# A change to a kernel

A Trainium2 kernel in Tile. Each change is traced through the code before it is run; then its result is given, and at the end why.

## The inputs

From the reference program:

~~~python
D_MODEL = 1024
BATCH = 1
SEQ = 256
DEPTH = 2
CTX_LEN = 256
GRID_W = 64
HEAD_DIM = 64
NA_HEADS = 6
NA_WIN_H = 8
NA_WIN_W = 16
NA_QBLK_W = 16
NA_KBLK_W = NA_QBLK_W + NA_WIN_W
SW_HEADS = 6
SW_KV_HEADS = 2
SW_WINDOW = 128
SW_BLOCK = 128
CONV_DIM = 256
CONV_WIDTH = 31
D_FF = 2816
ROPE_BASE = 10000.0
EPS = 1e-6
NEG_INF = -1e30
N_BRANCH = 3
N_MOD = 9
A_DIM = NA_HEADS * HEAD_DIM
B_Q_DIM = SW_HEADS * HEAD_DIM
B_KV_DIM = SW_KV_HEADS * HEAD_DIM
IN_DIM = 3 * A_DIM + B_Q_DIM + 2 * B_KV_DIM + 2 * CONV_DIM + N_BRANCH * D_MODEL
SPLIT_POINTS = (A_DIM, 2 * A_DIM, 3 * A_DIM, 3 * A_DIM + B_Q_DIM,
                3 * A_DIM + B_Q_DIM + B_KV_DIM, 3 * A_DIM + B_Q_DIM + 2 * B_KV_DIM,
                3 * A_DIM + B_Q_DIM + 2 * B_KV_DIM + 2 * CONV_DIM)
kernel_name = 'hybrid_natten_swa_conformer_prefix_dit_block'
_drawn_inputs = setup_inputs
def setup_inputs(seed: int = 0) -> dict:
    key = jax.random.key(seed)
    ks = jax.random.split(key, 32)
    f32 = jnp.float32
    D = D_MODEL
    nrm = lambda k, shape, fan_in: jax.random.normal(k, shape, f32) * fan_in ** -0.5
    small = lambda k, shape, s: jax.random.normal(k, shape, f32) * s
    return {
        'x': jax.random.normal(ks[0], (BATCH, SEQ, D), f32),
        'c': jax.random.normal(ks[1], (BATCH, D), f32),
        'ctx': jax.random.normal(ks[2], (BATCH, CTX_LEN, D), f32),
        'c_ctx': jax.random.normal(ks[3], (D,), f32),
        'w_ada': nrm(ks[4], (DEPTH, D, N_MOD * D), D),
        'b_ada': small(ks[5], (DEPTH, N_MOD * D), 0.02),
        'norm_g': 1.0 + small(ks[6], (DEPTH, 3, D), 0.05),
        'w_ffn1_gu': nrm(ks[7], (DEPTH, D, 2 * D_FF), D),
        'w_ffn1_down': nrm(ks[8], (DEPTH, D_FF, D), D_FF),
        'w_ffn2_gu': nrm(ks[9], (DEPTH, D, 2 * D_FF), D),
        'w_ffn2_down': nrm(ks[10], (DEPTH, D_FF, D), D_FF),
        'w_in': nrm(ks[11], (DEPTH, D, IN_DIM), D),
        'b_gate': small(ks[12], (DEPTH, N_BRANCH * D), 0.02),
        'na_rpb': small(ks[13], (DEPTH, NA_HEADS, 2 * NA_WIN_H - 1, 2 * NA_WIN_W - 1), 0.1),
        'sw_sink': small(ks[14], (DEPTH, SW_HEADS), 0.5),
        'conv_dw_w': nrm(ks[15], (DEPTH, CONV_WIDTH, CONV_DIM), CONV_WIDTH),
        'conv_dw_b': small(ks[16], (DEPTH, CONV_DIM), 0.02),
        'conv_ln_g': 1.0 + small(ks[17], (DEPTH, CONV_DIM), 0.05),
        'conv_ln_b': small(ks[18], (DEPTH, CONV_DIM), 0.02),
        'w_out_a': nrm(ks[19], (DEPTH, A_DIM, D), A_DIM),
        'w_out_b': nrm(ks[20], (DEPTH, B_Q_DIM, D), B_Q_DIM),
        'w_out_c': nrm(ks[21], (DEPTH, CONV_DIM, D), CONV_DIM),
        'w_out': nrm(ks[22], (DEPTH, D, D), D),
        'final_g': 1.0 + small(ks[23], (D,), 0.05),
    }
def setup_inputs(seed=0):
    import zlib
    import numpy as np
    out = dict(_drawn_inputs(seed))
    spreads = {}
    factors = {'b_gate': 8.0,
     'na_rpb': 8.0,
     'sw_sink': 8.0,
     'conv_dw_b': 7.482,
     'conv_ln_g': 3.814,
     'conv_ln_b': 8.0}
    for name, (base, spread) in spreads.items():
        noise = np.random.default_rng([zlib.crc32(name.encode()), seed]).standard_normal(out[name].shape)
        drawn = base * np.exp(spread * noise) if base else spread * noise
        out[name] = __import__('jax').numpy.asarray(drawn.astype(out[name].dtype))
    for name, factor in factors.items():
        out[name] = (out[name] * factor).astype(out[name].dtype)
    return out
~~~

## The kernel

This version passes the check below. Parts that the changes do not touch are left out, as marked.

~~~python
from collections import deque
from contextlib import ExitStack
from itertools import cycle
import numpy as np
import concourse.bass as bass
import concourse.tile as tile
from concourse import mybir
from concourse._compat import with_exitstack
F32 = mybir.dt.float32
F32R = mybir.dt.float32r
AF = mybir.ActivationFunctionType
ALU = mybir.AluOpType
AX = mybir.AxisListType
P = 128
D = 1024
KD = 8
NX = 256
NT = 512
DEPTH = 2
DFF = 2816
KF = 22
GRID_W = 64
WIN_W = 16
HD = 64
CONV_W = 31
CPAD = CONV_W // 2
EPS = 1e-6
NEG = -1e30
NMOD = 9
MT = NMOD * KD
QSCALE = HD ** -0.5
QA, KA, VA, QB, KB, VB, U, GT = 0, 384, 768, 1152, 1536, 1664, 1792, 2304
QB_ORDER = (0, 3, 1, 4, 2, 5)
V_C = 0
V_BADA = V_C + 2 * KD
V_NG = V_BADA + DEPTH * MT
V_FG = V_NG + DEPTH * 3 * KD
V_BG = V_FG + KD
V_CW = V_BG + DEPTH * 24
V_CB = V_CW + DEPTH * 2 * CONV_W
V_LG = V_CB + DEPTH * 2
V_LB = V_LG + DEPTH * 2
V_SK = V_LB + DEPTH * 2
V_N = V_SK + DEPTH * 6
C_COS = 0
C_SIN = C_COS + NX
C_MSW = C_SIN + NX
C_N = C_MSW + 3 * NX
SEG = NX + 2 * CPAD
PH_N = C_N + 2 * 2 * SEG
NQ = NX + 2
WB, WS = 8, 4
W_AHEAD = 3
N_AFTER = 300
N_EARLY = 2
N_WT = DEPTH * (2 * (2 * KF * KD + KD * KF) + 42 * KD + KD * (3 + 3 + 2) + KD * KD)
ADA_W = (KF - 2) * 2 * KD + 6 * KF
ADA_END = (48, 88, 128)
N_ADA = DEPTH * MT - 16
N_SLOTS = 62
LOOKAHEAD = 1
N_TAP = 3
N_TB = 2
N_RAWP = 4
N_WLP = 8
N_WHP = 8
N_YF = 1
N_ROT = 2
N_PF = 4
N_PT = 8
N_POOL = 2
CV_V = (1, 1)
CV_RATE = ((1, 2), (2, 5))
N_FIRST = {0: 4, 1: 7, 2: 5}
@with_exitstack
def dit_block_kernel(ctx, tc, xT, vec, ident_d, const, crow, gfin, rpb, ws, ada0, adaT, out):
    nc = tc.nc
    cpool = ctx.enter_context(tc.tile_pool(name="cpool", bufs=1))
    rawp = ctx.enter_context(tc.tile_pool(name="rawp", bufs=N_RAWP))
    whp = ctx.enter_context(tc.tile_pool(name="whp", bufs=N_WHP))
    wlp = ctx.enter_context(tc.tile_pool(name="wlp", bufs=N_WLP))
    slots = ctx.enter_context(tc.tile_pool(name="slots", bufs=N_SLOTS))
    small = ctx.enter_context(tc.tile_pool(name="small", bufs=8))
    psum = ctx.enter_context(tc.tile_pool(name="psum", bufs=8, space=bass.MemoryType.PSUM))
    plan = []
    uid = [0]
    def nm(s):
        uid[0] += 1
        return f"{s}_{uid[0]}"
    def S(dt=F32, name="s"):
        return slots.tile([P, 2 * NQ], dt, tag="s", name=nm(name))
    def S2(name):
        return S(F32R, name + "h"), S(F32R, name + "l")
    def ring(n, dt, name):
        return cycle([S(dt, name) for _ in range(n)])
    def PS(name="ps"):
        return psum.tile([P, NT], F32, tag="ps", name=nm(name))
    def f32(ap):
        return ap.bitcast(F32)
    def split(hi, lo, src):
        nc.scalar.activation(out=hi, in_=src, func=AF.Copy)
        nc.vector.tensor_tensor(out=lo, in0=src, in1=f32(hi), op=ALU.subtract)
    hx, hc = slice(0, NX), slice(NX, NT)
    half = (hx, hc)
    vt = cpool.tile([P, V_N], F32, name="vt")
    nc.scalar.dma_start(vt[:, :V_BADA], vec[:, :V_BADA])
    nc.scalar.dma_start(vt[:, V_BADA:], vec[:, V_BADA:])
    R = [cpool.tile([P, NT], F32, name=f"R{k}") for k in range(KD)]
    ident = cpool.tile([P, P], F32, name="ident")
    nc.scalar.dma_start(ident, ident_d)
    onesC = cpool.tile([P, P], F32, name="onesC")
    nc.vector.memset(onesC, 1.0 / 256)
    oneD = cpool.tile([P, 1], F32, name="oneD")
    nc.vector.memset(oneD, 1.0 / D)
    eps = cpool.tile([P, 1], F32, name="eps")
    nc.vector.memset(eps, EPS)
    pick = cpool.tile([4, 2], F32, name="pick")
    nc.vector.tensor_tensor(out=pick, in0=ident[:4, 0:2], in1=ident[:4, 2:4], op=ALU.add)
    spare = cpool.tile([P, 1], F32, name="spare")
    junk = cpool.tile([P, NT], F32, name="junk")
    nc.scalar.activation(out=spare, in_=oneD, func=AF.Silu)
    cs = S(name="cs")[:, :KD * 32].rearrange("p (k s) -> p k s", s=32)
    nc.gpsimd.memset(cs, 0.0)
    nc.scalar.activation(
        out=cs[:, :, 0:2], in_=vt[:, V_C:V_C + 2 * KD].rearrange("p (k s) -> p k s", s=2), func=AF.Silu
    )
    def phase():
        return cpool.tile([P, PH_N], F32, tag="phase", name=nm("phase"))
    mod, modA, modG = [], [], []
    for l in range(DEPTH):
        mod.append(cpool.tile([P, MT, 2], F32, name=f"mod{l}"))
        modA.append(cpool.tile([P, 3, KD, 2], F32, name=f"modA{l}"))
        modG.append(cpool.tile([P, 3, KD, 2], F32, name=f"modG{l}"))
    def shift(l, br, k, s):
        return mod[l][:, 3 * br * KD + k, s:s + 1]
    def mod_chunk(l, ch, ks=slice(0, KD)):
        br, what = divmod(ch, 3)
        n = ks.stop - ks.start
        src = mod[l][:, ch * KD + ks.start:ch * KD + ks.stop, :]
        if what == 1:
            tmp = small.tile([P, KD, 2], F32, tag="modt", name=nm("modt"), bufs=1)
            nc.vector.tensor_scalar(out=tmp[:, :n], in0=src, scalar1=1.0, scalar2=None, op0=ALU.add)
            o = V_NG + (l * 3 + br) * KD
            nc.vector.tensor_tensor(
                out=modA[l][:, br, ks], in0=tmp[:, :n],
                in1=vt[:, o + ks.start:o + ks.stop].unsqueeze(2).to_broadcast([P, n, 2]), op=ALU.mult,
            )
        elif what == 2:
            nc.vector.tensor_scalar(
                out=modG[l][:, br], in0=src, scalar1=0.5, scalar2=None, op0=ALU.mult
            )
    sel = cpool.tile([P, 4], F32, name="sel")
    nc.vector.tensor_tensor(
        out=sel.rearrange("p (j s) -> p j s", j=2),
        in0=ident[:, :64].rearrange("p (j q) -> p j q", j=2)[:, :, 0:2],
        in1=ident[:, 64:].rearrange("p (j q) -> p j q", j=2)[:, :, 0:2], op=ALU.add)
    def ada_load(ch, q):
        raws = [S(name="araw") for _ in range(KD // 2)]
        for i, raw in enumerate(raws):
            nc.sync.dma_start(raw[:, :NT], ada0[ch, q, i])
        return raws
    def ada_first(ch, q, raws):
        pa = PS("ada")
        for i, raw in enumerate(raws):
            for h in range(2):
                for j in range(2):
                    o = 2 * h + j
                    nc.tensor.matmul(
                        pa[32 * o:32 * o + 32, :P], cs[:, 2 * i + h, :], raw[:, o * P:(o + 1) * P],
                        start=(i == 0), stop=(i == len(raws) - 1),
# ... lines 171 to 176 left out
        ks = slice(2 * q, 2 * q + 2)
# ... lines 178 to 184 left out
    class Ada:
        def __init__(self):
            self.n = 0
            self.rows = None
        def enter(self, late):
            self.rows = phase()[:, :2 * D].rearrange("p (s k) -> p s k", s=2)
            nc.vector.tensor_copy(self.rows[:, 0, 0:1], late)
            nc.gpsimd.dma_start(self.rows, crow.unsqueeze(0).to_broadcast([P, 2, D]))
            nc.scalar.activation(out=self.rows, in_=self.rows, func=AF.Silu)
        def run(self, n):
            for _ in range(n):
                l, t = divmod(self.n + 16, MT)
                if t % KD == 0:
                    self.acc = small.tile([P, KD, 2, 2], F32, tag="macc", name=nm("macc"), bufs=2)
                raw = rawp.tile([P, D], F32, tag="raw", name=nm("araw"))
# ... lines 200 to 219 left out
    class Stream:
        def __init__(self):
            self.pos = 0
            self.made = 0
            self.ahead = 0
            self.blks = deque()
            self.raws = deque()
            self.loaded = 0
        def load(self):
            raw = rawp.tile([P, WB * P], F32, tag="raw", name=nm("raw"))
            nc.sync.dma_start(raw, ws[self.loaded])
            self.raws.append(raw)
            self.loaded += 1
        def make(self):
            o = self.made % WB * P
            if o == 0:
                if not self.raws:
                    self.load()
                self.raw = self.raws.popleft()
            hi = whp.tile([P, WS * P], F32R, tag="wh", name=nm("wh"))
            lo = wlp.tile([P, WS * P], F32R, tag="wl", name=nm("wl"))
            split(hi, lo, self.raw[:, o:o + WS * P])
            self.made += WS
            self.blks.append((hi, lo))
        def one(self, name, l, r, c):
            i = self.pos
            self.pos += 1
            plan.append((name, l, r, c))
            if i % WS == 0:
                if i:
                    self.blks.popleft()
                while self.made < min(i + (1 + self.ahead) * WS, N_WT):
                    self.make()
            o = (i % WS) * P
            return self.blks[0][0][:, o:o + P], self.blks[0][1][:, o:o + P]
        def col(self, name, l, c, n=KD):
            return [self.one(name, l, k * P, c) for k in range(n)]
        def rows(self, name, l, c, n=KD):
            for k in range(n):
                yield self.one(name, l, k * P, c)
        def wide(self, name, l, r, cs):
            o = (self.pos % WS) * P
            for c in cs:
                self.one(name, l, r, c)
            n = len(cs)
            return self.blks[0][0][:, o:o + n * P], self.blks[0][1][:, o:o + n * P]
    W = Stream()
    def mm3(ps, w, x, start, stop):
        (wh, wl), (xh, xl) = w, x
        nc.tensor.matmul(ps, wh, xh, start=start, stop=False)
        nc.tensor.matmul(ps, wh, xl, start=False, stop=False)
        nc.tensor.matmul(ps, wl, xh, start=False, stop=stop)
    def steps(ps, wts, xs, sl):
        n = len(wts)
        for k in range(n):
            mm3(ps[:, sl], wts[k], (xs[k][0][:, sl], xs[k][1][:, sl]), k == 0, k == n - 1)
            yield
    def gemm(*a):
        for _ in steps(*a):
            pass
    def inv_root(groups, nt, unit):
        pt = PS("sums")
        for t in range(nt):
            for i, g in enumerate(groups):
                nc.tensor.matmul(
                    pt[:, t:t + 1], g[:, t * P:(t + 1) * P], unit, start=i == 0, stop=i == len(groups) - 1
                )
        sd = small.tile([P, 4], F32, tag="sd", name=nm("sd"), bufs=2)
        nc.scalar.activation(out=sd[:, :nt], in_=pt[:, :nt], func=AF.Sqrt, bias=eps)
        nc.vector.reciprocal(out=sd[:, :nt], in_=sd[:, :nt])
        return sd
    def inv_rms(groups, nq, unit, out, new=S):
        nt = nq // P
        sd = inv_root(groups, nt, unit)
        dg = new(name="diag")
        for t in range(nt):
            nc.vector.tensor_scalar(
                out=dg[:, t * P:(t + 1) * P], in0=ident, scalar1=sd[:, t:t + 1], scalar2=256.0,
                op0=ALU.mult, op1=ALU.mult,
            )
        yield
        pb = PS("rstd")
        nc.tensor.matmul(pb[:, :nq], onesC, dg[:, :nq], start=True, stop=True)
        rs = new(name="rs")
        nc.scalar.activation(out=rs[:, :nq], in_=pb[:, :nq], func=AF.Copy)
        out.append(rs)
    class Norm:
        def __init__(self, l, br, sets):
            self.l, self.br, self.sets = l, br, sets
            self.nq = NX * len(sets)
            self.n_first = N_FIRST[len(sets)]
            self.Q = [None] * KD
            self.sq = None
            self.rs = None
            self.H = None
        def square(self, k, eng=None, apart=False):
            full = slice(0, self.nq)
            sq = S(name="sq")
            nc.scalar.activation(out=sq[:, full], in_=R[k][:, full], func=AF.Square)
            if k == 0:
                self.sq = sq
                return
            if apart:
                self.last = sq
                return
            if eng is None:
                eng = nc.vector if k == KD - 1 else nc.gpsimd
            a = self.sq
            eng.tensor_tensor(out=a[:, full], in0=a[:, full], in1=sq[:, full], op=ALU.add)
        def scale(self, k):
            l, br, n = self.l, self.br, len(self.sets)
            qh, ql = S2("q")
            for s in self.sets:
                A = modA[l][:, br, k, s:s + 1]
                q = slice(NQ * s, NQ * s + NX)
                nc.scalar.activation(out=qh[:, q], in_=R[k][:, half[s]], func=AF.Identity, scale=A)
                nc.vector.scalar_tensor_tensor(
                    out=ql[:, q], in0=R[k][:, half[s]], scalar=A, in1=f32(qh[:, q]),
                    op0=ALU.mult, op1=ALU.subtract,
                )
            b = mod[l][:, 3 * br * KD + k, :n].unsqueeze(2).to_broadcast([P, n, 2])
            bh, bl = (t.rearrange("p (s c) -> p s c", c=NQ)[:, :n, NX:] for t in (qh, ql))
            nc.scalar.activation(out=bh, in_=b, func=AF.Copy)
            nc.vector.tensor_tensor(out=bl, in0=b, in1=f32(bh), op=ALU.subtract)
            self.Q[k] = (qh, ql)
        def tile(self, k):
            self.square(k)
            self.scale(k)
        def first(self, fns, n):
            wts = [f() for f in fns[:n]]
            pss = [[PS("f") for _ in self.sets] for _ in wts]
            gen, res = None, []
            at = (2, 3) if len(self.sets) == 2 else (3, 6)
            for k in range(KD):
                if k == at[0]:
                    gen = inv_rms([self.sq], self.nq, oneD, res)
                if k in at:
                    next(gen, None)
                for i, w in enumerate(wts):
                    for s in self.sets:
                        self.on_q(pss[i][s], w, k, s)
            self.rs = res[0]
            self.H = []
            self.hidden(range(4))
            out = [self.parts(p) for p in pss]
            self.hidden(range(4, KD))
            for f in fns[n:]:
                w = f()
                p = [PS("f") for _ in self.sets]
                for k in range(KD):
                    for s in self.sets:
                        self.on_q(p[s], w, k, s)
                out.append(self.parts(p))
            return out
        def on_q(self, ps, w, k, s):
            q = slice(NQ * s, NQ * (s + 1))
            mm3(ps[:, :NQ], w[k], (self.Q[k][0][:, q], self.Q[k][1][:, q]), k == 0, k == KD - 1)
        def parts(self, p):
            out = []
            t = S(name="fs")
            for s in self.sets:
                b = small.tile([P, 1], F32, tag="fb", name=nm("fb"), bufs=16)
                nc.vector.tensor_copy(b, p[s][:, NX:NX + 1])
                sl = half[s]
                nc.vector.tensor_tensor(out=t[:, sl], in0=p[s][:, :NX], in1=self.rs[:, sl], op=ALU.mult)
                out.append((t[:, sl], sl, b))
            return out
        def normed(self, k):
            t = S(name="nt")
            for s in self.sets:
                sl = half[s]
                nc.vector.scalar_tensor_tensor(
                    out=t[:, sl], in0=R[k][:, sl], scalar=modA[self.l][:, self.br, k, s:s + 1], in1=self.rs[:, sl],
                    op0=ALU.mult, op1=ALU.mult,
                )
            return t
        def hidden(self, ks, nts=None):
            l, br = self.l, self.br
            full = slice(0, self.nq)
            for k in ks:
                h, lo = S2("H")
                self.H.append((h, lo))
                if k >= KD - N_POOL:
                    t = S(name="nt")
                    nc.gpsimd.tensor_tensor(out=t[:, full], in0=R[k][:, full], in1=self.rs[:, full], op=ALU.mult)
                    for s in self.sets:
                        nc.scalar.activation(
                            out=t[:, half[s]], in_=t[:, half[s]], func=AF.Identity,
                            bias=shift(l, br, k, s), scale=modA[l][:, br, k, s:s + 1],
                        )
                    split(h[:, full], lo[:, full], t[:, full])
                    continue
                t = nts[k] if nts else self.normed(k)
                for s in self.sets:
                    sl, B = half[s], shift(l, br, k, s)
                    nc.scalar.activation(out=h[:, sl], in_=t[:, sl], func=AF.Identity, bias=B)
                    nc.vector.scalar_tensor_tensor(
                        out=lo[:, sl], in0=t[:, sl], scalar=B, in1=f32(h[:, sl]), op0=ALU.add, op1=ALU.subtract,
                    )
    def traced():
        return len(nc.cur_bb.bb.instructions)
    def in_order(begin, end, n):
        prev = {}
        for j, i in enumerate(list(nc.cur_bb.bb.instructions)[begin:end + n], begin):
            if i.engine in prev:
                tc.add_manual_dep(i, prev[i.engine], mybir.DependencyInfo(
                    mybir.DependencyClass.NoSync, mybir.DependencyReason.DATA), reason="in_order")
            if j < end:
                prev[i.engine] = i.name
    class FirstNorm(Norm):
        def scale(self, k):
            qh, ql = S2("q")
            for s in self.sets:
                A, sl = modA[0][:, 0, k, s:s + 1], half[s]
                nc.scalar.activation(out=qh[:, sl], in_=R[k][:, sl], func=AF.Identity, scale=A)
                nc.vector.scalar_tensor_tensor(
                    out=ql[:, sl], in0=R[k][:, sl], scalar=A, in1=f32(qh[:, sl]),
                    op0=ALU.mult, op1=ALU.subtract,
                )
            self.Q[k] = (qh, ql)
        def first(self, fns, n):
            self.begin = traced()
            return self.blocks(fns)
        def done(self):
            in_order(self.begin, self.end, N_AFTER)
        def blocks(self, fns):
            n = len(fns)
            gens = [f() for f in fns]
            wts, pss, res = [[] for _ in fns], [PS("f") for _ in fns], []
            def load_x(*ks):
                for k in ks:
                    nc.sync.dma_start(R[k], xT[:, k, :])
            def go(gen):
                next(gen, None)
            def weights(k):
                for w, g in zip(wts, gens):
                    w.append(next(g))
            def prod(k, which=range(n)):
                for i in which:
                    mm3(pss[i], wts[i][k], [t[:, :NT] for t in self.Q[k]], k == 0, k == KD - 1)
            raws = []
            for q in range(2):
                raws.append(ada_load(1, q))
                W.load()
                load_x(2 * q, 2 * q + 1)
# ... lines 465 to 468 left out
            for q in range(4):
                k = 2 * q
                if q < 2:
                    raws.append(ada_load(1, q + 2))
                    W.load()
                    load_x(k + 4, k + 5)
                self.scale(k)
                weights(k + 1)
                prod(k)
                self.scale(k + 1)
                self.square(k, nc.vector)
                self.square(k + 1, nc.vector)
                if q == 3:
                    break
                a = ada_first(1, q + 1, raws[q + 1])
                go(a)
                prod(k + 1, [0])
                weights(k + 2)
                go(a)
                prod(k + 1, range(1, n))
            zero = [ada_load(0, q) for q in range(4)]
            W.load()
            W.load()
            norm = inv_rms([self.sq], self.nq, oneD, res)
            z = [ada_first(0, q, raws) for q, raws in enumerate(zero)]
            prod(KD - 1, [0, 1])
            go(z[0])
            go(norm)
            go(z[0])
            go(z[1])
            prod(KD - 1, [2])
            go(z[1])
            b = mod[0][:, :KD, :]
            bb = cpool.tile([P, KD, 4], F32R, name="bb")
            brs = []
            def parts_of(h):
                ks = slice(4 * h, 4 * h + 4)
                split(bb[:, ks, 0:2], bb[:, ks, 2:4], b[:, ks])
            def product_of(h):
                pb = PS("fb")
                for i, w in enumerate(wts):
                    for k in range(4 * h, 4 * h + 4):
                        for j in range(2):
                            nc.tensor.matmul(
                                pb[:4, i * P:(i + 1) * P], bb[:, k, :], w[k][j],
                                start=k == 4 * h and j == 0, stop=k == 4 * h + 3 and j == 1)
                return pb
            def rows_of(pb):
                br = S(name="br")
                nc.scalar.activation(out=br[:4, :n * P], in_=pb[:4, :n * P], func=AF.Copy)
                brs.append(br)
            parts_of(0)
            go(norm)
            self.rs = res[0]
            self.H = []
            prod(KD - 1, [3])
            nts = [self.normed(k) for k in range(3)]
            go(z[2])
            go(z[3])
            pb = product_of(0)
            go(z[2])
            go(z[3])
            parts_of(1)
            rows_of(pb)
            pb = product_of(1)
            for _ in range(N_EARLY):
                W.make()
            self.hidden(range(2), nts)
            rows_of(pb)
            self.hidden([2], nts)
            nts += [self.normed(k) for k in range(3, KD - N_POOL)]
            self.hidden(range(3, KD - N_POOL), nts)
            self.end = traced()
            self.hidden(range(KD - N_POOL, KD))
            pc = PS("fc")
            for i in range(n):
                for h, br in enumerate(brs):
                    nc.tensor.matmul(
                        pc[:, 2 * i:2 * i + 2], br[:4, i * P:(i + 1) * P], pick, start=h == 0, stop=h == 1)
            sb = small.tile([P, 2 * n], F32, tag="sb", name=nm("sb"), bufs=1)
            nc.vector.tensor_copy(sb, pc[:, :2 * n])
            out = []
            for i, ps in enumerate(pss):
                t = S(name="fs")
                nc.vector.tensor_tensor(out=t[:, :NT], in0=ps, in1=self.rs[:, :NT], op=ALU.mult)
                out.append([(t[:, half[s]], half[s], sb[:, 2 * i + s:2 * i + s + 1]) for s in self.sets])
            return out
    def residual(l, br, f, ps, sets):
        for s in sets:
            nc.vector.scalar_tensor_tensor(
                out=R[f][:, half[s]], in0=ps[:, half[s]], scalar=modG[l][:, br, f, s:s + 1], in1=R[f][:, half[s]],
                op0=ALU.mult, op1=ALU.add,
            )
    def project(l, br, name, xs, sets, nxt, bg=lambda f: 0):
        for f in range(KD):
            ps = PS("pr")
            gemm(ps, W.col(name, l, f * P, len(xs)), xs, slice(0, NX * len(sets)))
            residual(l, br, f, ps, sets)
            nxt(f)
            if f == KD - 2:
                nc.scalar.activation(out=spare, in_=R[f][:, 0:1], func=AF.Sqrt, bias=eps, scale=0.0)
            ada.run(bg(f))
    def ffn(l, br, norm, nxt, ada_end=None):
        name = "w_ffn1" if br == 0 else "w_ffn2"
        sets = norm.sets
        full = slice(0, NX * len(sets))
        cols = [c for i in range(KF) for c in (i * P, DFF + i * P)]
        nf = norm.n_first
        todo = cols[nf:]
        if isinstance(norm, FirstNorm):
            pend = norm.first([lambda c=c: W.rows(name + "_gu", l, c) for c in cols[:nf]], nf)
        else:
            pend = norm.first([lambda c=c: W.col(name + "_gu", l, c) for c in cols[:nf]], 3)
        if ada_end:
            ada.enter(mod[l][:, 3 * br * KD, 0:1])
        n0 = ada.n
        def bg(i):
            if not ada_end or i < 2:
                return 0
            at = min(i - 1, KF - 2) * 2 * KD + max(i + 1 - KF, 0) * KF
            return n0 + (ada_end - n0) * min(at, ADA_W) // ADA_W - ada.n
        G = []
        for i in range(KF):
            while len(pend) < 2:
                ps = PS("g")
                gemm(ps, W.col(name + "_gu", l, todo.pop(0)), norm.H, full)
                pend.append([(ps[:, full], full, None)])
            a, b = pend.pop(0), pend.pop(0)
            gh, gl = S2("g")
            g = S(name="g")
            if len(a) < len(b):
                ps, sl, _ = a[0]
                a = [(ps[:, half[s]], half[s], None) for s in sets]
            if len(b) < len(a):
                ps, sl, _ = b[0]
                b = [(ps[:, half[s]], half[s], None) for s in sets]
            for pa, pb in zip(a, b):
                sl = pa[1]
                if pa[2] is None:
                    nc.scalar.activation(out=g[:, sl], in_=pa[0], func=AF.Silu)
                else:
                    t, _, bias = pa
                    nc.scalar.activation(out=g[:, sl], in_=t, func=AF.Silu, bias=bias)
                if pb[2] is None:
                    nc.vector.tensor_tensor(out=g[:, sl], in0=pb[0], in1=g[:, sl], op=ALU.mult)
                else:
                    t, _, bias = pb
                    nc.vector.scalar_tensor_tensor(
                        out=g[:, sl], in0=t, scalar=bias, in1=g[:, sl], op0=ALU.add, op1=ALU.mult)
            split(gh[:, full], gl[:, full], g[:, full])
            G.append((gh, gl))
            ada.run(bg(i))
        if isinstance(norm, FirstNorm):
            norm.done()
        project(l, br, name + "_down", G, sets, nxt, lambda f: bg(KF + f))
    def middle(l, norm, nxt):
        last = l == DEPTH - 1
        full = slice(0, NT)
        qs = hx if last else full
        nst = 1 if last else 2
        sets = [0] if last else [0, 1]
        nu = 2 if last else 3
        def pair(name):
            if not last:
                return S2(name)
            t = S(F32R, name)
            return t[:, hx], t[:, hc]
# ... lines 636 to 642 left out
        def w_in(c):
            return W.col("w_in", l, c)
        cols = [KA + j * P for j in range(3)] + [U + 256, U]
        fb = norm.first([lambda c=c: w_in(c) for c in cols], 3)
        rows = (slice(0, HD), slice(HD, P))
# ... lines 648 to 656 left out
        for s, (pg, pu) in enumerate(zip(fb[3][:nst], fb[4])):
# ... lines 658 to 665 left out
        H = norm.H
        def block(c, sl):
            ps = PS("b")
            for _ in steps(ps, w_in(c), H, sl):
                yield
            return ps
        def now(gen):
            while True:
                try:
                    next(gen)
                except StopIteration as e:
                    return e.value
        pg = now(block(U + 256 + P, qs))
# ... lines 679 to 687 left out
        def after(n, fn):
            due.append([n * (2 if last else 1), fn])
        def tick(n=1):
            for d in due:
                d[0] -= n
            while due and due[0][0] <= 0:
                due.pop(0)[1]()
        def flush():
            while due:
                due.pop(0)[1]()
        yc = []
        def conv():
            accs = [S(name="cacc") for _ in range(2)]
            cw = small.tile([P, 2 * CONV_W], F32, tag="cw", name=nm("cw"), bufs=1)
# ... lines 702 to 704 left out
            def wide(t):
                return t[:, qs].rearrange("p (s t) -> p s t", t=NX)
# ... lines 707 to 721 left out
            def new(name):
                return next(taps)
            def mean():
                pm = PS("cmean")
                for c in range(2):
                    nc.tensor.matmul(pm[:, qs], onesC, accs[c][:, qs], start=c == 0, stop=c == 1)
                for c in range(2):
                    nc.vector.tensor_tensor(out=accs[c][:, qs], in0=accs[c][:, qs], in1=pm[:, qs], op=ALU.subtract)
                    q = new("csq")
                    nc.scalar.activation(out=q[:, qs], in_=accs[c][:, qs], func=AF.Square)
                    sq.append(q)
                after(14, sums)
            def sums():
                gen.append(inv_rms(sq, qs.stop, onesC[:, 0:1], res, new))
                next(gen[0])
                after(14, rest)
# ... lines 738 to 759 left out
        def run(gen, n):
            for _ in range(n):
                if next(gen, "end") == "end":
                    return
# ... lines 764 to 770 left out
        V = [[S(F32R, "v") for _ in range(2)] for _ in range(4)]
# ... lines 772 to 775 left out
        qa, qb, kb = [], [], []
        def query(j):
            ps = yield from block(QA + j * P, qs)
            qh, ql = pair("q")
            nc.scalar.activation(out=qh[:, qs], in_=ps[:, qs], func=AF.Copy, scale=-QSCALE)
            nc.vector.scalar_tensor_tensor(
                out=ql[:, qs], in0=ps[:, qs], scalar=-QSCALE, in1=f32(qh[:, qs]),
                op0=ALU.mult, op1=ALU.subtract)
            qa.append((qh, ql))
        def rope(ps, scale, sl):
            z, t = next(rots), next(rots)
            nc.scalar.activation(out=z[:, sl], in_=ps[:, sl], func=AF.Copy, scale=scale)
            for i in range(4):
                r, o = slice(i * 32, (i + 1) * 32), slice((i ^ 1) * 32, ((i ^ 1) + 1) * 32)
                nc.vector.scalar_tensor_tensor(
                    out=t[r, hx], in0=ps[o, hx], scalar=scale, in1=sinT[r], op0=ALU.mult, op1=ALU.mult)
            nc.gpsimd.tensor_tensor(out=z[:, hx], in0=z[:, hx], in1=cosT, op=ALU.mult)
            nc.gpsimd.tensor_tensor(out=z[:, hx], in0=z[:, hx], in1=t[:, hx], op=ALU.add)
            return z
        def key_b():
            ps = yield from block(KB, full)
            z = rope(ps, 1.0, full)
            kh, kl = S2("kb")
            split(kh[:, full], kl[:, full], z[:, full])
            kb.append((kh, kl))
        def query_b(j):
            ps = PS("qb")
            yield from steps(ps, [W.one("w_in_qb", l, k * P, j) for k in range(KD)], H, qs)
            z = rope(ps, -QSCALE, qs)
            qh, ql = pair("qx")
            split(qh[:, qs], ql[:, qs], z[:, qs])
            qb.append((qh, ql))
        M = [None] * KD
        gates, halves = {}, []
        def gate(b, f):
            pg = yield from block(GT + b * D + f * P, qs)
            if halves:
                g = halves.pop()
            else:
                t = S(name="gate")
                g = t[:, qs]
                if last:
                    halves.append(t[:, hc])
            o = b * KD + f
            nc.scalar.activation(out=g, in_=pg[:, qs], func=AF.Tanh, bias=hb[:, o:o + 1], scale=0.5)
            gates[b, f] = g
# ... lines 822 to 849 left out
        hb = small.tile([P, 24], F32, tag="hb", name=nm("hb"), bufs=2)
        o = V_BG + l * 24
        nc.vector.tensor_scalar(out=hb, in0=vt[:, o:o + 24], scalar1=0.5, scalar2=None, op0=ALU.mult)
        nsink = small.tile([P, 6], F32, tag="nsink", name=nm("nsink"), bufs=2)
        o = V_SK + l * 6
        nc.vector.tensor_scalar(out=nsink, in0=vt[:, o:o + 6], scalar1=-1.0, scalar2=None, op0=ALU.mult)
        class Pair:
            def __init__(self, kind, j):
                self.kind, self.j = kind, j
                self.tb = None
                self.pf = {}
                self.p = [{} for _ in range(2)]
            def bias(self):
                if self.kind or self.tb is not None:
                    return
                self.tb = []
                for s in range(2):
                    t = next(tbs)
                    v = t[:, :6 * GRID_W]
                    nc.scalar.dma_start(v, rpb[l, 2 * self.j + s])
                    nc.scalar.activation(out=v, in_=v, func=AF.Copy, scale=-1.0)
                    self.tb.append(t)
            def qk(self, u):
# ... lines 873 to 875 left out
                if u < 2:
                    jobs = [(slice(0, NT), slice(u * P, (u + 1) * P), full)]
                else:
                    jobs = [(half[i], slice(NX + i * P, NX + (i + 1) * P), hc) for i in range(2)]
                for o, c, k in jobs:
                    for i, (a, b) in enumerate(((qh, kh), (qh, kl), (ql, kh))):
                        for s, r in enumerate(rows):
                            nc.tensor.matmul(pss[s][:, o], a[r, c], b[r, k], start=i == 0, stop=i == 2)
                return pss
            def soft(self, u, pss):
                self.pf[u] = [self.soft_one(u, s, ps) for s, ps in enumerate(pss)]
            def soft_one(self, u, s, ps):
                pf = next(pfs)
                st = small.tile([P, 8], F32, tag="st", name=nm("st"))
                n = 1 if u < 2 else 2
                w = NT // n
                h = self.j + 3 * s
                if u < 2 and self.kind == 0:
                    nc.vector.tensor_reduce(out=st[:, 4:5], in_=ps[:, hc], axis=AX.X, op=ALU.min)
                    nc.vector.tensor_tensor_reduce(
                        out=ps[:, hx], in0=ps[:, hx], in1=self.tb[s][:, (2 - 2 * u) * GRID_W:(6 - 2 * u) * GRID_W],
                        scale=1.0, scalar=st[:, 4:5], op0=ALU.add, op1=ALU.min, accum_out=st[:, 0:1],
                    )
                elif u < 2:
                    v = ps.rearrange("p (n k) -> p n k", n=2)
                    nc.vector.tensor_tensor_reduce(
                        out=v, in0=v, in1=msw[:, u::2 - u, :][:, :2], scale=1.0, scalar=nsink[:, h:h + 1],
                        op0=ALU.add, op1=ALU.min, accum_out=st[:, 0:1],
                    )
                else:
# ... lines 906 to 910 left out
                for i in range(n):
                    nc.scalar.activation(
                        out=pf[:, i * w:(i + 1) * w], in_=ps[:, i * w:(i + 1) * w], func=AF.Exp,
                        bias=st[:, i:i + 1], scale=-1.0, accum_out=st[:, 2 + i:3 + i],
                    )
                if self.kind == 1:
                    o = V_SK + l * 6 + h
                    nc.scalar.activation(out=st[:, 4:4 + n], in_=st[:, 0:n], func=AF.Exp, bias=vt[:, o:o + 1])
                    nc.vector.tensor_tensor(
                        out=st[:, 2:2 + n], in0=st[:, 2:2 + n], in1=st[:, 4:4 + n], op=ALU.add)
                nc.vector.reciprocal(out=st[:, 6:6 + n], in_=st[:, 2:2 + n])
                for i in range(n):
                    c = slice(i * w, (i + 1) * w)
                    r = st[:, 6 + i:7 + i]
                    if s:
                        nc.gpsimd.tensor_scalar(out=pf[:, c], in0=pf[:, c], scalar1=r, scalar2=None, op0=ALU.mult)
                    else:
                        nc.scalar.activation(out=pf[:, c], in_=pf[:, c], func=AF.Copy, scale=r)
                return pf
            def turn(self, u):
                if u == 0:
                    return
                for s in range(2):
                    if u == 1:
# ... lines 935 to 938 left out
                    for name, parts in jobs:
                        pt = PS("pt")
                        for n, (v, o, i) in enumerate(parts):
                            nc.tensor.transpose(
                                pt[:, n * P:(n + 1) * P], self.pf[v][s][:, o + i * P:o + (i + 1) * P], ident)
                        h, lo = next(pts), next(pts)
                        split(h[:, :NT], lo[:, :NT], pt)
                        self.p[s][name] = (h, lo)
            def pv(self, u):
                j = 3 if self.kind else self.j
                if u == 1:
                    self.po = [PS("pv") for _ in range(2)]
                sl, jobs = (hx, [("loc", 0), ("ctx", 2)]) if u == 1 else (hc, [("cc", 2)])
                for s in range(2):
                    n, m = len(jobs) * 4, 0
                    for name, t0 in jobs:
                        for i in range(2):
                            c = (j % 2 * 2 + s) * P
                            k = slice(i * NX, (i + 1) * NX)
                            for p in self.p[s][name]:
                                nc.tensor.matmul(
                                    self.po[s][:, sl], V[t0 + i][j // 2][:, c:c + P], p[:, k],
                                    start=m == 0, stop=m == n - 1)
                                m += 1
                if u == nu - 1:
                    h, lo = pair("y")
                    y = next(yfs)
                    for r, po in zip(rows, self.po):
                        nc.scalar.activation(out=y[r, qs], in_=po[HD:, qs], func=AF.Copy)
                        nc.vector.tensor_tensor(out=y[r, qs], in0=po[:HD, qs], in1=y[r, qs], op=ALU.add)
                    split(h[:, qs], lo[:, qs], y[:, qs])
                    (yb if self.kind else ya).append((h, lo))
                    npv[0] += 1
        npv = [0]
        def chain(*gens):
            for g in gens:
                yield from g
        ahead = {b: [(b, f) for f in range(KD)] for b in range(3)}
        def some(b, n):
            out, ahead[b][:n] = ahead[b][:n], []
            return [gate(*bf) for bf in out]
# ... lines 980 to 989 left out
        def taps(n):
            a, b = CV_RATE[l]
            if n * a % b < a:
                run(cv, 1)
        def step(n):
            nonlocal done
            for _ in range(n):
                done += 1
                if next(fill, "end") == "end":
                    flush()
                    return
                taps(done)
                tick()
        us = [(h, u) for h in (Pair(kind, j) for kind in range(2) for j in range(3)) for u in range(nu)]
        us[0][0].bias()
        for n, _ in enumerate(chain(query(0), query(1))):
            taps(n)
        LA = LOOKAHEAD
        N = len(us)
        W.ahead = W_AHEAD
# ... lines 1010 to 1031 left out
        W.ahead = 0
# ... lines 1033 to 1037 left out
    def held(fn, k):
        if put_off:
            f, j = put_off.pop()
            f(j)
        if fn:
            put_off.append((fn, k))
    both = [0, 1]
    norm = FirstNorm(0, 0, both)
    norm.n_first = N_FIRST[0]
    for l in range(DEPTH):
        last = l == DEPTH - 1
        nxt = Norm(l, 1, both)
        ffn(l, 0, norm, nxt.tile, ADA_END[2 * l])
        norm, nxt = nxt, Norm(l, 2, [0] if last else both)
        middle(l, norm, nxt.tile)
        norm = nxt
# ... lines 1054 to 1063 left out
            def final(k):
                nxt.square(k, apart=k == KD - 1)
                pt = PS("fin")
                for t in range(2):
                    nc.tensor.transpose(pt[:, t * P:(t + 1) * P], R[k][:, t * P:(t + 1) * P], ident)
                for t in range(2):
                    h, c = divmod(k * P, NT)
                    nc.vector.tensor_tensor(
                        out=fin[t][h][:, c:c + P], in0=pt[:, t * P:(t + 1) * P],
                        in1=gf[:, k * P:(k + 1) * P], op=ALU.mult)
# ... lines 1074 to 1088 left out
def feature_tiles(v):
    v = np.asarray(v)
    return np.ascontiguousarray(v.reshape(-1, P).T)
# ... lines 1092 to 1097 left out
    nf = HD // 4
# ... lines 1099 to 1153 left out
SHAPES = {
# ... lines 1155 to 1157 left out
def program(nc):
    args = [nc.dram_tensor(f"in_{n}_dram", s, F32, kind="ExternalInput").ap() for n, s in SHAPES.items()]
    out = nc.dram_tensor("out_0_dram", (NX, D), F32, kind="ExternalOutput").ap()
    with tile.TileContext(nc) as tc:
        return dit_block_kernel(tc, *args, out)
def kernel(**inputs):
    import concourse.bacc as bacc
    from concourse.bass_utils import run_bass_kernel_spmd
    nc = bacc.Bacc("TRN2", target_bir_lowering=False, num_devices=1)
    plan = program(nc)
    arrays = {f"in_{k}_dram": v for k, v in pack(inputs, plan).items()}
    r = run_bass_kernel_spmd(nc, [arrays], core_ids=[0])
    return r.results[0]["out_0_dram"].reshape(1, NX, D)
~~~

## The check

Each version is built for the chip and then run in the instruction-level simulator with its race detector on. The run must end, and the outputs must be finite and agree with the reference within bounds. A version can fail by a data race, a semaphore race, a deadlock, NaN or inf, wrong values, a read of memory that it has not written, or a refusal by the build. The simulator fills memory that was never written with NaN and refuses most reads of bytes that still belong to an earlier tile. Tile gives a tile its slot at its first write; tiles of one tag take their slots in the order in which the code first writes them, while other ready work may be reordered; a deadlock over slots is found when the kernel is built.

## Change 1, to the kernel above

~~~diff
--- before.py
+++ after.py
@@ -52,7 +52,7 @@
 WB, WS = 8, 4
 W_AHEAD = 3
 N_AFTER = 300
-N_EARLY = 2
+N_WHOLE = 3
 N_WT = DEPTH * (2 * (2 * KF * KD + KD * KF) + 42 * KD + KD * (3 + 3 + 2) + KD * KD)
 ADA_W = (KF - 2) * 2 * KD + 6 * KF
 ADA_END = (48, 88, 128)
@@ -114,8 +114,10 @@
     nc.vector.memset(oneD, 1.0 / D)
     eps = cpool.tile([P, 1], F32, name="eps")
     nc.vector.memset(eps, EPS)
-    pick = cpool.tile([4, 2], F32, name="pick")
-    nc.vector.tensor_tensor(out=pick, in0=ident[:4, 0:2], in1=ident[:4, 2:4], op=ALU.add)
+    pick = cpool.tile([P, 8], F32, name="pick")
+    byblk = ident.rearrange("p (i q) -> p i q", i=4)
+    nc.vector.tensor_tensor(
+        out=pick.rearrange("p (i s) -> p i s", i=4), in0=byblk[:, :, 0:2], in1=byblk[:, :, 2:4], op=ALU.add)
     spare = cpool.tile([P, 1], F32, name="spare")
     junk = cpool.tile([P, NT], F32, name="junk")
     nc.scalar.activation(out=spare, in_=oneD, func=AF.Silu)
@@ -311,7 +313,7 @@
             self.Q = [None] * KD
             self.sq = None
             self.rs = None
-            self.H = None
+            self.H = [None] * KD
         def square(self, k, eng=None, apart=False):
             full = slice(0, self.nq)
             sq = S(name="sq")
@@ -359,7 +361,6 @@
                     for s in self.sets:
                         self.on_q(pss[i][s], w, k, s)
             self.rs = res[0]
-            self.H = []
             self.hidden(range(4))
             out = [self.parts(p) for p in pss]
             self.hidden(range(4, KD))
@@ -393,29 +394,37 @@
                     op0=ALU.mult, op1=ALU.mult,
                 )
             return t
-        def hidden(self, ks, nts=None):
-            l, br = self.l, self.br
+        def times_rms(self, k):
+            t = S(name="nt")
             full = slice(0, self.nq)
+            nc.gpsimd.tensor_tensor(out=t[:, full], in0=R[k][:, full], in1=self.rs[:, full], op=ALU.mult)
+            return t
+        def modulate(self, k, t):
+            for s in self.sets:
+                nc.scalar.activation(
+                    out=t[:, half[s]], in_=t[:, half[s]], func=AF.Identity,
+                    bias=shift(self.l, self.br, k, s), scale=modA[self.l][:, self.br, k, s:s + 1],
+                )
+        def finish(self, k, t):
+            full = slice(0, self.nq)
+            h, lo = self.H[k] = S2("H")
+            split(h[:, full], lo[:, full], t[:, full])
+        def shifted(self, k, t):
+            h, lo = self.H[k] = S2("H")
+            for s in self.sets:
+                sl, B = half[s], shift(self.l, self.br, k, s)
+                nc.scalar.activation(out=h[:, sl], in_=t[:, sl], func=AF.Identity, bias=B)
+                nc.vector.scalar_tensor_tensor(
+                    out=lo[:, sl], in0=t[:, sl], scalar=B, in1=f32(h[:, sl]), op0=ALU.add, op1=ALU.subtract,
+                )
+        def hidden(self, ks):
             for k in ks:
-                h, lo = S2("H")
-                self.H.append((h, lo))
                 if k >= KD - N_POOL:
-                    t = S(name="nt")
-                    nc.gpsimd.tensor_tensor(out=t[:, full], in0=R[k][:, full], in1=self.rs[:, full], op=ALU.mult)
-                    for s in self.sets:
-                        nc.scalar.activation(
-                            out=t[:, half[s]], in_=t[:, half[s]], func=AF.Identity,
-                            bias=shift(l, br, k, s), scale=modA[l][:, br, k, s:s + 1],
-                        )
-                    split(h[:, full], lo[:, full], t[:, full])
-                    continue
-                t = nts[k] if nts else self.normed(k)
-                for s in self.sets:
-                    sl, B = half[s], shift(l, br, k, s)
-                    nc.scalar.activation(out=h[:, sl], in_=t[:, sl], func=AF.Identity, bias=B)
-                    nc.vector.scalar_tensor_tensor(
-                        out=lo[:, sl], in0=t[:, sl], scalar=B, in1=f32(h[:, sl]), op0=ALU.add, op1=ALU.subtract,
-                    )
+                    t = self.times_rms(k)
+                    self.modulate(k, t)
+                    self.finish(k, t)
+                else:
+                    self.shifted(k, self.normed(k))
     def traced():
         return len(nc.cur_bb.bb.instructions)
     def in_order(begin, end, n):
@@ -439,13 +448,12 @@
             self.Q[k] = (qh, ql)
         def first(self, fns, n):
             self.begin = traced()
-            return self.blocks(fns)
+            return self.blocks(fns, n)
         def done(self):
             in_order(self.begin, self.end, N_AFTER)
-        def blocks(self, fns):
-            n = len(fns)
-            gens = [f() for f in fns]
-            wts, pss, res = [[] for _ in fns], [PS("f") for _ in fns], []
+        def blocks(self, fns, n):
+            gens = [f() for f in fns[:n]]
+            wts, pss, res = [[] for _ in gens], [PS("f") for _ in gens], []
             def load_x(*ks):
                 for k in ks:
                     nc.sync.dma_start(R[k], xT[:, k, :])
@@ -486,6 +494,8 @@
                 weights(k + 2)
                 go(a)
                 prod(k + 1, range(1, n))
+            bb = cpool.tile([P, KD, 32], F32R, name="bb")
+            nc.gpsimd.memset(f32(bb), 0.0)
             zero = [ada_load(0, q) for q in range(4)]
             W.load()
             W.load()
@@ -499,52 +509,51 @@
             prod(KD - 1, [2])
             go(z[1])
             b = mod[0][:, :KD, :]
-            bb = cpool.tile([P, KD, 4], F32R, name="bb")
-            brs = []
             def parts_of(h):
                 ks = slice(4 * h, 4 * h + 4)
                 split(bb[:, ks, 0:2], bb[:, ks, 2:4], b[:, ks])
             def product_of(h):
-                pb = PS("fb")
-                for i, w in enumerate(wts):
-                    for k in range(4 * h, 4 * h + 4):
-                        for j in range(2):
+                for k in range(4 * h, 4 * h + 4):
+                    for j in range(2):
+                        for i in range(n):
                             nc.tensor.matmul(
-                                pb[:4, i * P:(i + 1) * P], bb[:, k, :], w[k][j],
-                                start=k == 4 * h and j == 0, stop=k == 4 * h + 3 and j == 1)
-                return pb
-            def rows_of(pb):
-                br = S(name="br")
-                nc.scalar.activation(out=br[:4, :n * P], in_=pb[:4, :n * P], func=AF.Copy)
-                brs.append(br)
+                                pb[32 * i:32 * i + 32, :P], bb[:, k, :], wts[i][k][j],
+                                start=k == 0 and j == 0, stop=k == KD - 1 and j == 1)
             parts_of(0)
             go(norm)
             self.rs = res[0]
-            self.H = []
-            prod(KD - 1, [3])
-            nts = [self.normed(k) for k in range(3)]
+            by_pool = {k: self.times_rms(k) for k in range(KD - N_POOL, KD)}
+            nts = [self.normed(0)]
             go(z[2])
             go(z[3])
-            pb = product_of(0)
+            pb = PS("fb")
+            product_of(0)
             go(z[2])
             go(z[3])
+            prod(KD - 1, [3])
             parts_of(1)
-            rows_of(pb)
-            pb = product_of(1)
-            for _ in range(N_EARLY):
-                W.make()
-            self.hidden(range(2), nts)
-            rows_of(pb)
-            self.hidden([2], nts)
-            nts += [self.normed(k) for k in range(3, KD - N_POOL)]
-            self.hidden(range(3, KD - N_POOL), nts)
+            product_of(1)
+            more = [f() for f in fns[n:]]
+            pg = [PS("g") for _ in more]
+            pc = PS("fc")
+            def blocks_of(k):
+                for p, g in zip(pg, more):
+                    mm3(p, next(g), [t[:, :NT] for t in self.H[k]], k == 0, k == KD - 1)
+            W.make()
+            self.shifted(0, nts[0])
+            br = S(name="br")
+            nc.scalar.activation(out=br[:, :P], in_=pb[:, :P], func=AF.Copy)
+            blocks_of(0)
+            nc.tensor.matmul(pc[:, :2 * n], br[:, :P], pick, start=True, stop=True)
+            for k in range(1, KD - N_POOL):
+                self.shifted(k, self.normed(k))
+                blocks_of(k)
+                if k in (3, 5):
+                    self.modulate(KD - N_POOL + k // 4, by_pool[KD - N_POOL + k // 4])
+            for k in range(KD - N_POOL, KD):
+                self.finish(k, by_pool[k])
+                blocks_of(k)
             self.end = traced()
-            self.hidden(range(KD - N_POOL, KD))
-            pc = PS("fc")
-            for i in range(n):
-                for h, br in enumerate(brs):
-                    nc.tensor.matmul(
-                        pc[:, 2 * i:2 * i + 2], br[:4, i * P:(i + 1) * P], pick, start=h == 0, stop=h == 1)
             sb = small.tile([P, 2 * n], F32, tag="sb", name=nm("sb"), bufs=1)
             nc.vector.tensor_copy(sb, pc[:, :2 * n])
             out = []
@@ -552,7 +561,7 @@
                 t = S(name="fs")
                 nc.vector.tensor_tensor(out=t[:, :NT], in0=ps, in1=self.rs[:, :NT], op=ALU.mult)
                 out.append([(t[:, half[s]], half[s], sb[:, 2 * i + s:2 * i + s + 1]) for s in self.sets])
-            return out
+            return out + [[(p, slice(0, NT), None)] for p in pg]
     def residual(l, br, f, ps, sets):
         for s in sets:
             nc.vector.scalar_tensor_tensor(
@@ -576,7 +585,8 @@
         nf = norm.n_first
         todo = cols[nf:]
         if isinstance(norm, FirstNorm):
-            pend = norm.first([lambda c=c: W.rows(name + "_gu", l, c) for c in cols[:nf]], nf)
+            pend = norm.first([lambda c=c: W.rows(name + "_gu", l, c) for c in cols[:nf + N_WHOLE]], nf)
+            todo = todo[N_WHOLE:]
         else:
             pend = norm.first([lambda c=c: W.col(name + "_gu", l, c) for c in cols[:nf]], 3)
         if ada_end:
@@ -922,7 +932,7 @@
                 for i in range(n):
                     c = slice(i * w, (i + 1) * w)
                     r = st[:, 6 + i:7 + i]
-                    if s:
+                    if s and last:
                         nc.gpsimd.tensor_scalar(out=pf[:, c], in0=pf[:, c], scalar1=r, scalar2=None, op0=ALU.mult)
                     else:
                         nc.scalar.activation(out=pf[:, c], in_=pf[:, c], func=AF.Copy, scale=r)
~~~

### Trace

1. Hunks in order.
- `N_EARLY = 2` becomes `N_WHOLE = 3`.
- `pick` grows from `[4, 2]` to `[P, 8]`, built from `ident` viewed as four blocks of 32 columns.
- `self.H` becomes a preset list. `hidden` is divided into `times_rms`, `modulate`, `finish` and `shifted` (tag "s").
- `blocks` takes `n`. `gens` covers only the first 4 of 7 functions.
- `bb` grows from `[P, KD, 4]` to `[P, KD, 32]` F32R, with a GpSimd memset through `f32(bb)`.
- `product_of` writes one PSUM tile at `pb[32 * i:32 * i + 32, :P]`. `br` becomes one tile, and `pc` comes from one matmul.
- `pg` adds three PSUM tiles, filled by `blocks_of`.
- `ffn` takes 7 columns up front and trims `todo`.
- `if s` becomes `if s and last` in `soft_one`.

2. `pick` values. Entry `[p, 2i+s]` is `ident[p, 32i+s] + ident[p, 32i+2+s]`. `pc[m, 2i+s]` is then `br[32i+s, m] + br[32i+2+s, m]`, the sum of the hi row and the lo row of block i. `sb[:, 2 * i + s:...]` reads that column. Does `br` hold NaN in rows 4 to 31 of a quadrant? The memset zeroes columns 4 to 31 of `bb`, and M is 32, so those rows of `pb` are written as zero. The values hold.

3. H indices. Steps k = 1..5 call `shifted`. At k=3 the index is 6 + 3//4 = 6, and at k=5 it is 6 + 5//4 = 7, so both `by_pool` tiles are modulated before `finish(6)` and `finish(7)`. H[0] is written by `self.shifted(0, nts[0])` before `blocks_of(0)`. `shift` reads `mod[0]` only after the second `go(z[3])`. For other norms, `hidden(range(4))` and `hidden(range(4, KD))` fill all eight entries. `self.rs` is set before `times_rms`. This closes.

4. Weight stream. The first four generators take positions 0..31, groups 0..7, which fill the 8 `wh` and 8 `wl` slots. `W.make()` makes group 8 in group 0's slot, whose last reads are in `product_of(0)` (k = 0..3), already traced. At k=0 the positions are 32, 33, 34: position 32 pops group 7 and leaves group 8 in front, with made=36. At k=1 they are 35, 36, 37, and 36 pops group 8 and makes group 9. The last trip ends at position 55, group 13, in slot 5, freed by `product_of(1)`. Position 56 starts group 14 and stays aligned. Six raws are loaded ahead by the printed `W.load()` calls. The seventh comes from `make`, into a slot whose splits are done. `plan` is recorded in `one`, so packing follows the order.

5. Columns in `ffn`. `cols[:7]` go to `first`, `todo = cols[4:]` then `[3:]` is `cols[7:]`, 37 entries, and 7 + 37 = 44. At i=2 both entries are `pg` tiles with bias None. At i=3 one `pg` pairs with a fresh gemm of `cols[7]`. Right.

6. PSUM slots. `pss` holds 4, `pb` 1 and `pg` 3, giving 8. `pc` is the ninth tile. Does it deadlock? `pb` is last read by the ACT copy into `br`, traced before the `pc` matmul, and that copy needs only `product_of(1)`, already issued on TensorE. `pc` takes that bank. `z` tiles are consumed before `product_of(1)`, as far as the printed `go` calls show, since part of `ada_first` is left out. After the in-order region the drains of `pss` and `pc` free banks. No cycle is seen.

7. Accumulation in `pb`. The four blocks lie in four quadrants of one bank. The flag `start=k == 0 and j == 0` is raised once per i, and the Trainium skill's PSUM page says groups in different quadrants of one bank are independent. The interleaving over i closes by that.

8. Operand legality in `product_of`. Both `bb[:, k, :]` and `wts[i][k][j]` are F32R, with outputs at start partitions 0, 32, 64 and 96. The older `pb[:4, ...]` started at 0. In `ada_first`, `cs` and `raw` are F32, not F32R. Can a float32r matmul sit in a column tile other than the first? The Trainium skill's PSUM page says float32r matmuls force col_grp=0xf, all four column groups, while the tensor engine page ties an output start partition to its column tile. The two sit badly together for i = 1, 2, 3. This points to a refusal but states none, so the question stays open.

9. Space. `bb` was 8·4·4 = 128 bytes per partition and is now 8·32·4 = 1024, growth 896. `pick` was 8 bytes, padded to 32, and is now 32. Sums with padding to 32 bytes per partition:
- slots: 2·258·4 = 2064, padded 2080, × 62 = 128960.
- `rawp` 4·4096, `whp` 8·2048, `wlp` 8·2048: 49152 together, running 178112.
- `cpool` before the change: vt 412 words, 1664 padded; R 16384; ident and onesC 1024; oneD, eps, pick, spare 128; junk 2048; phase 2424 words, 9696; mod 1152; modA and modG 768; sel 32; bb 128. That is 33024, running 211136.
- `small`: modt 64, macc 256, sd 64, fb 512, cw 256, hb 192, nsink 64, st 256, sb 32, total 1696.
Sum before: 212832 bytes.

10. Limit. The Trainium skill's SBUF page gives 224 KiB active less 16 KiB of descriptor scratch, 208 KiB = 212992 bytes. The version before leaves 160 bytes, in accord with its passing. After the change the sum is 212832 + 896 = 213728, which is 736 over. Can anything printed be given back? `N_SLOTS`, the pool sizes and the padded sizes of the other `cpool` tiles are unchanged, and every `cpool` tag keeps its own slot. Left-out lines could only add tiles. Without padding the sum would be near 212148 and would fit, so the finding rests on the 32-byte padding, which is how the pools reserve SBUF.

11. Remaining hunk. With `if s and last`, layer 0 scales `pf` by ACT with `scale=r`, the form the s=0 branch uses, on the same tile. The GpSimd memset of `bb` precedes the splits into columns 0..3, and Tile orders overlapping writes. Both close.

12. Weighing. The dataflow, stream, bank count and indices trace clean. Two build matters remain: `bb` overruns the SBUF budget by 736 bytes on the padded count, and float32r matmuls aimed at column tiles 32, 64 and 96 are doubtful. Both would be met before anything runs. The forecast is that the build refuses the kernel, most likely for lack of space.

Verdict before the run: the build refuses it (chance of passing: 14 in 100).

### Result

The version was refused by the build.

~~~text
ValueError: Not enough space for pool "small" with 1.65625 kb per partition, max_allocated=0 in MemoryType.SB. There was 0.78125 kb per partition left
  Pool allocated at kernel.py:83
  line 1177, in kernel: plan = program(nc)
  line 1172, in program: return dit_block_kernel(tc, *args, out)
~~~

## Trying a fix

Steps 9 and 10 found this fault. Pool "small" asks for 1.65625 kb, 1696 bytes, with 0.78125 kb, 800 bytes, left: 896 short, exactly the growth of `bb`. Step 10's 736 assumed 160 bytes not available. Sharing the idle "phase" slot frees all 1024 bytes without costing a working slot.

~~~diff
--- before.py
+++ after.py
@@ -495,5 +495,5 @@
                 go(a)
                 prod(k + 1, range(1, n))
-            bb = cpool.tile([P, KD, 32], F32R, name="bb")
+            bb = cpool.tile([P, KD, 32], F32R, tag="phase", name="bb")
             nc.gpsimd.memset(f32(bb), 0.0)
             zero = [ada_load(0, q) for q in range(4)]
~~~

A tag's slot takes its largest tile, and `PH_N` needs 9696 bytes, so `bb` adds nothing: 1824 bytes remain for the 1696 of "small". The new risk is the slot's order: the rows of `ada.enter` wait for `product_of(1)`, traced earlier, so no cycle follows. A left-out earlier use of `phase` is unlikely. The float32r column tiles of step 8 remain the main doubt, which the space error may have hidden. Chance of passing: 72 in 100.

The patched version was refused by the build.

~~~text
DOES NOT COMPILE: (Matmult: I-607)Source Kernel "kernel:"File "kernel.py",line 519 [INTERNAL_ERROR] [NCC_IXCG864] ISA check failed
 6# 0x000055EF7AD3D59B in bin/walrus_driver
[cut]
~~~

### A second try, on top of the first

The run shows the first fault gone: "small" found its space and the build went on to code generation. The fault it hid is the one step 8 left open. The message, cut after its stack, names `Matmult` I-607 at line 519 and a failed ISA check. Counted from the hunk at 509, line 519 is the `nc.tensor.matmul` of `product_of`. It multiplies F32R by F32R with M = 32 into `pb[32 * i:32 * i + 32, :P]`, so blocks 1 to 3 start at partitions 32, 64 and 96. By the Trainium skill's PSUM page a float32r matmul forces all four column groups, which clashes with such a column tile. A repair must keep the four quadrants but read fp32. `ada_first` already builds that shape from F32 operands; other printed F32R products start at partition 0.

~~~diff
--- before.py
+++ after.py
@@ -518,5 +518,5 @@
                         for i in range(n):
                             nc.tensor.matmul(
-                                pb[32 * i:32 * i + 32, :P], bb[:, k, :], wts[i][k][j],
+                                pb[32 * i:32 * i + 32, :P], f32(bb[:, k, :]), f32(wts[i][k][j]),
                                 start=k == 0 and j == 0, stop=k == KD - 1 and j == 1)
             parts_of(0)
~~~

Both operands are bitcast together, so each product is plain fp32 over the same bytes, and the hi and lo parts still sum through `pick`. The shape, 32 stationary and 128 moving columns into four quadrants, is that of `ada_first`. Space and slots do not change, and scheduling had already ended without a deadlock. What remains is a later refusal that this one hid, or a fault seen only in the simulator; both look less likely than a pass. Chance of passing: 88 in 100.

The patched version passed the check.

The run bears out both mends: the build completes and the outputs agree. It was not run on a chip. The second message names no rule, so the column-group reading is inferred. That "phase" was "idle" guessed at left-out lines. "A repair must keep the four quadrants" is too strong: four column ranges at partition 0, as in the version before, are legal, if no `start` falls while another group of that bank is open. The patch cures the fault, giving up float32r in this product; by its size `bb` would also fit a slot, as `cs` does.

## Why change 1 failed

Space: every pool's reservation must fit in what remains of the partition, and `cpool` keeps a slot per tag for the whole kernel. The first message shows that rule at work. Before the change `bb` was four columns wide, and the reservations fitted with nothing to spare.

Column tiles: the start partition of an output picks its column tile, by the Trainium skill's tensor engine page, so it is inferred that a float32r product, which forces all four column groups, has no place at a later tile. The second refusal, and the pass once the operands were read as fp32, agree with this. The version before wrote `pb[:4, i * P:(i + 1) * P]`, at partition 0 for every block, and so never met the rule.

On a chip. The build refuses this version, so no program exists and nothing reaches a chip.

The trace in hindsight. The forecast was right. Steps 8, 9 and 10 hold the deciding facts: the growth of `bb`, the request of `small`, and the float32r outputs at partitions 32, 64 and 96.

Step 10 is false in "leaves 160 bytes": nothing was left. It is false in "736 over" (step 12 repeats "736 bytes"): the shortfall is 896. Its unpadded "near 212148" recounts to 212116. The message's 1.65625 kb settles the doubt about 32-byte padding, since unpadded `small` would be 1192 bytes.

Step 8's open question was answered by the second run, once the space check no longer came first: code generation refused that matmul. The patched version reads both operands as fp32 and passes. Step 6 rested partly on the left-out part of `ada_first`; the pass bears out its finding that nothing deadlocks.

To carry over. When a change widens the largest tile of a tag in a nearly full kernel, add the padded bytes of every pool's tags, each times the tag's own buffers, and treat a computed margin of a few hundred bytes as unsure where lines are left out or the builder's limit is not known exactly. A refusal for space can hide a later one, so when a matmul moves to another column tile, check that its dtype is allowed there.
